# A change to a kernel

A Trainium2 kernel in raw Bass. Each change is traced through the code before it is run; then its result is given, and at the end why.

## The inputs

From the reference program:

~~~python
D_MODEL = 1024
BATCH = 1
SEQ = 512
DEPTH = 1
CHUNK = 64
SSD_DIM = D_MODEL
SSD_HEAD_DIM = 64
SSD_HEADS = SSD_DIM // SSD_HEAD_DIM
SSD_NGROUPS = 2
SSD_STATE = 128
SSD_CONV = 4
POOL_DIM = D_MODEL
POOL_WINDOWS = (2, 4, 8, 16)
POOL_GROUPS = len(POOL_WINDOWS)
POOL_GROUP_DIM = POOL_DIM // POOL_GROUPS
MIX_DIM = SSD_DIM + POOL_DIM
CONV_DIM = SSD_DIM + 2 * SSD_NGROUPS * SSD_STATE
IN_DIM = SSD_DIM + CONV_DIM + SSD_HEADS + POOL_DIM
D_FF = 2816
NORM_EPS = 1e-6
kernel_name = "hybrid_ssd_pool_macaron_block"
_drawn_inputs = setup_inputs
def setup_inputs(seed: int = 0) -> dict:
    key = jax.random.key(seed)
    ks = jax.random.split(key, 24)
    f32 = jnp.float32
    def nrm(k, shape, scale):
        return jax.random.normal(k, shape, f32) * scale
    def gain(k, shape):
        return 1.0 + 0.05 * jax.random.normal(k, shape, f32)
    L = DEPTH
    dt0 = jnp.exp(jax.random.uniform(ks[9], (L, SSD_HEADS), f32) * (math.log(0.1) - math.log(1e-3)) + math.log(1e-3))
    dt_bias = dt0 + jnp.log(-jnp.expm1(-dt0))
    return {
        "x": jax.random.normal(ks[0], (BATCH, SEQ, D_MODEL), f32),
        "ffn1_norm": gain(ks[1], (L, D_MODEL)),
        "ffn1_w_gate": nrm(ks[2], (L, D_MODEL, D_FF), D_MODEL ** -0.5),
        "ffn1_w_up": nrm(ks[3], (L, D_MODEL, D_FF), D_MODEL ** -0.5),
        "ffn1_w_down": nrm(ks[4], (L, D_FF, D_MODEL), D_FF ** -0.5),
        "mix_norm": gain(ks[5], (L, D_MODEL)),
        "w_in": nrm(ks[6], (L, D_MODEL, IN_DIM), D_MODEL ** -0.5),
        "conv_w": nrm(ks[7], (L, SSD_CONV, CONV_DIM), SSD_CONV ** -0.5),
        "conv_b": nrm(ks[8], (L, CONV_DIM), 0.02),
        "dt_bias": dt_bias,
        "a_log": jnp.log(jax.random.uniform(ks[10], (L, SSD_HEADS), f32, 1.0, 16.0)),
        "d_skip": gain(ks[11], (L, SSD_HEADS)),
        "ssd_norm": gain(ks[12], (L, SSD_DIM)),
        "pool_w": nrm(ks[13], (L, POOL_GROUPS, POOL_GROUP_DIM, POOL_GROUP_DIM), POOL_GROUP_DIM ** -0.5),
        "pool_scale": gain(ks[14], (L, POOL_DIM)),
        "w_out": nrm(ks[15], (L, MIX_DIM, D_MODEL), MIX_DIM ** -0.5),
        "ffn2_norm": gain(ks[16], (L, D_MODEL)),
        "ffn2_w_gate": nrm(ks[17], (L, D_MODEL, D_FF), D_MODEL ** -0.5),
        "ffn2_w_up": nrm(ks[18], (L, D_MODEL, D_FF), D_MODEL ** -0.5),
        "ffn2_w_down": nrm(ks[19], (L, D_FF, D_MODEL), D_FF ** -0.5),
        "final_norm": gain(ks[20], (D_MODEL,)),
    }
def setup_inputs(seed=0):
    import zlib
    import numpy as np
    out = dict(_drawn_inputs(seed))
    spreads = {}
    factors = {'conv_b': 4.047, 'ffn2_norm': 3.817}
    for name, (base, spread) in spreads.items():
        noise = np.random.default_rng([zlib.crc32(name.encode()), seed]).standard_normal(out[name].shape)
        drawn = base * np.exp(spread * noise) if base else spread * noise
        out[name] = __import__('jax').numpy.asarray(drawn.astype(out[name].dtype))
    for name, factor in factors.items():
        out[name] = (out[name] * factor).astype(out[name].dtype)
    return out
~~~

## The kernel

This version passes the check below. Parts that the changes do not touch are left out, as marked.

~~~python
from contextlib import ExitStack
import numpy as np
import concourse.bass as bass
from concourse import mybir
F32 = mybir.dt.float32
F32R = mybir.dt.float32r
ALU = mybir.AluOpType
ACT = mybir.ActivationFunctionType
P = 128
S = 512
D = 1024
DK = D // P
# ... lines 13 to 16 left out
HD = D // HEADS
GROUPS = 2
HG = HEADS // GROUPS
LOW = 32
SPLIT = LOW + HEADS
STATE = 128
CH = 128
NC = S // CH
HALF = S // 2
TAPS = 4
CONV = D + 2 * GROUPS * STATE
CT = CONV // P
# ... lines 29 to 31 left out
RING = 4
UB = 8
DOWN = (6, 6, 5, 5)
DOWN0 = (0, 6, 12, 17)
LAST_BANK, LAST_TOKENS, LAST_STAT = (5, 1), (7, 3), (0, 2)
N_GU = 2 * FT
N_DOWN = 4 * DK
M_FFN1 = 0
# ... lines 40 to 50 left out
R_N1, R_MIX, R_N2, R_CW, R_CB = 0, 8, 16, 24, 24 + TAPS * CT
R_SSDN = R_CB + CT
R_PS = R_SSDN + DK
R_ALL = R_PS + DK
POOL_BANKS = (1, 0, 2, 3, 4, 5, 6, 7)
SCRATCH = ("dt", "b0", "b1", "acs", "col", "x0", "x1", "x2", "x3", "state00", "state01", "state02",
           "x4", "x5", "x6", "x7", "state10", "state11", "state12", "stat0", "stat1")
SC = {name: i for i, name in enumerate(SCRATCH)}
U_ORDER = (6, 7, 4, 5, 2, 3, 0, 1)
SPLIT_AT = (12, 14, 15)
def cols(tile):
    return slice(tile * S, (tile + 1) * S) if isinstance(tile, int) else bass.ds(tile * S, S)
def block(tile):
    return slice(tile * P, (tile + 1) * P) if isinstance(tile, int) else bass.ds(tile * P, P)
def one(i):
    return slice(i, i + 1) if isinstance(i, int) else bass.ds(i, 1)
def build(nc, t, out):
    with ExitStack() as ctx:
        def sb(name, shape, dt=F32):
            return ctx.enter_context(nc.sbuf_tensor(name, shape, dt))
        def sem(name):
            return ctx.enter_context(nc.semaphore(name))
        raw = sb("w_raw", [P, RING, UB, P])
        whi = sb("w_hi_part", [P, RING, UB, P], F32R)
        wlo = sb("w_lo_part", [P, RING, UB, P], F32R)
        xT = sb("xT", [P, DK * S])
        xghi = sb("xghi", [P, DK * S], F32R)
        xglo = sb("xglo", [P, DK * S], F32R)
        rstd = sb("rstd", [P, S])
        sq = sb("sq", [P, 2, S])
        sumsq = sb("sumsq", [P, S])
        ones = sb("ones", [P, P])
        ident = sb("ident", [P, P])
        causal = sb("causal", [P, P])
        par = sb("par", [P, R_ALL])
        eps = sb("eps", [P, 1])
# ... lines 87 to 91 left out
        tok_rms = sb("tok_rms", [P, 2, NC])
        base = (nc.sbuf_base + 63) // 64 * 64
        def at(name, offset, shape, dt=F32):
            return nc.alloc_sbuf_tensor_at(name, shape, dt, offset=base + offset)
        KB = 1024
        acthi = at("acthi", 0, [P, FT * S], F32R)
# ... lines 98 to 103 stand in the diff
        gain_out = gate_buf[:, 0, :]
        act32 = at("act32", 96 * KB, [P, 2, S])
        xnew = act32
        xtok = at("xtok", 100 * KB, [P, NC, D])
        xdt = at("xdt", 0, [P, DK, NC, P])
        prev = at("prev", 16 * KB, [P, GROUPS, NC - 1, HG * HD])
        gm = at("gm", 28 * KB, [P, GROUPS, S])
        mixhi = at("mixhi", 0, [P, DK * S], F32R)
        mixlo = at("mixlo", 16 * KB, [P, DK * S], F32R)
        sp0 = [[at(f"sp0{n}{k}", (4 * i + 2 * k) * KB, [P, S], F32R) for k in range(2)] for i, n in enumerate("hl")]
        sp1 = [[at("sp1h0", 16 * KB, [P, S], F32R), at("sp1h1", 18 * KB, [P, S], F32R)],
               [at("sp1l0", 20 * KB, [P, S], F32R), at("sp1l1", 28 * KB, [P, S], F32R)]]
        xsT = at("xsT", 32 * KB, [P, DK * S])
# ... lines 117 to 142 left out
        PB = [ctx.enter_context(nc.psum_tensor(f"bank{i}", [P, S], F32)) for i in range(8)]
        landed = [sem(f"landed{i}") for i in range(RING)]
        w_hi, w_lo = sem("w_hi"), sem("w_lo")
        unit_done = sem("unit_done")
        x_landed = [sem(f"x_landed{i}") for i in range(DK // 2)]
        norm_landed, par_landed, alog_landed, gain_landed = sem("norm_landed"), sem("par_landed"), sem("alog_landed"), sem("gain_landed")
        out_landed = sem("out_landed")
        consts, pool_own = sem("consts"), sem("pool_own")
        x_in, x_ready = sem("x_in"), sem("x_ready")
        par_T, par_ready = sem("par_T"), sem("par_ready")
        xg_hi, xg_lo = sem("xg_hi"), sem("xg_lo")
        sq_ready, sum_own = sem("sq_ready"), sem("sum_own")
        stat_ready, std_ready, rstd_ready = sem("stat_ready"), sem("std_ready"), sem("rstd_ready")
# ... lines 156 to 158 left out
        pads, sel_made, sel_ready = sem("pads"), sem("sel_made"), sem("sel_ready")
        conv_id, tap_ready, conv_done, conv_sum, silu_done = (
            sem("conv_id"), sem("tap_ready"), sem("conv_done"), sem("conv_sum"), sem("silu_done"))
        scr_ready, scr_read = sem("scr_ready"), sem("scr_read")
        dt_fm_ready, abs_ready, exp_ready, aexp_ready = (
            sem("dt_fm_ready"), sem("abs_ready"), sem("exp_ready"), sem("aexp_ready"))
        a_ready, acs_hi, acs_lo = sem("a_ready"), sem("acs_hi"), sem("acs_lo")
        decay_in, decay_ready = sem("decay_in"), sem("decay_ready")
        g_mm, gm_ready = sem("g_mm"), sem("gm_ready")
        xst_ready, prev_ready = sem("xst_ready"), sem("prev_ready")
        a_bc, d_ready, e_ready, ea_ready = sem("a_bc"), sem("d_ready"), sem("e_ready"), sem("ea_ready")
        m_ready, ce_ready, y_done, y_read = sem("m_ready"), sem("ce_ready"), sem("y_done"), sem("y_read")
        win_ready, pooled_ready = sem("win_ready"), sem("pooled_ready")
        sp_hi, sp_lo, pool_mm, pool_hi, pool_lo = (
            sem("sp_hi"), sem("sp_lo"), sem("pool_mm"), sem("pool_hi"), sem("pool_lo"))
        sz_ready, yg_ready, ysq_ready, ysum_own = sem("sz_ready"), sem("yg_ready"), sem("ysq_ready"), sem("ysum_own")
        grms_ready, grstd_ready, yn_ready = sem("grms_ready"), sem("grstd_ready"), sem("yn_ready")
        mix_hi, mix_lo = sem("mix_hi"), sem("mix_lo")
        tok_ready, tok_read = sem("tok_ready"), sem("tok_read")
# ... lines 178 to 183 stand in the diff
        wu = [w[0].rearrange("(k p) f -> p k f", p=P) for w in (t["ffn1_w_up"], t["ffn2_w_up"])]
        wd = [w[0].rearrange("(k p) f -> p k f", p=P) for w in (t["ffn1_w_down"], t["ffn2_w_down"])]
        w_in = t["w_in"][0].rearrange("(k p) f -> p k f", p=P)
        w_out = t["w_out"][0].rearrange("(k p) f -> p k f", p=P)
        pool_w = t["pool_w"][0].rearrange("g (k p) f -> p (g k) f", p=P)
# ... lines 189 to 194 stand in the diff
            return slice(h * HALF, (h + 1) * HALF)
        def doublings(i):
            return U_ORDER[i] // 2 + 1
        def pool_output(engine, q):
            if q % 4 == 3:
                engine.wait_ge(unit_done, M_MIX + U_POOL + q // 4 + 1)
            else:
                engine.wait_ge(pool_mm, q + 1 - (q + 1) // 4)
        blk = ctx.enter_context(nc.Block())
# ... lines 204 to 214 stand in the diff
                sp.dma_start(dst, src).then_inc(landed[slot(m)], 16)
            def ffn_fetch(f, m0):
                def gate_up(i):
                    for j in range(4):
                        w = (wg, wu)[j % 2][f]
# ... lines 220 to 226 stand in the diff
                    for j in range(4):
# ... lines 228 to 239 stand in the diff
            sp.dma_start(skip_row[:, :], t["d_skip"][0].partition_broadcast(P)).then_inc(alog_landed, 16)
            m = M_MIX
            fetch(m + U_DT, 0, w_in[:, :, T0:T0 + P])
            for i, tile in enumerate(CONV_ORDER):
                fetch(m + U_CONV + i, 0, w_in[:, :, C0 + tile * P:C0 + (tile + 1) * P])
# ... lines 245 to 250 left out
            for i in range(DK):
                fetch(m + U_OUTP + i, 0, w_out[:, DK:2 * DK, block(i)])
            for i in range(DK):
                fetch(m + U_OUTS + i, 0, w_out[:, 0:DK, block(i)])
            ffn_fetch(1, M_FFN2)
            for c in range(NC):
                sp.wait_ge((out_even, out_odd)[c % 2], c // 2 + 1)
                sp.dma_start(out[0, block(c), :], xtok[:, c, :]).then_inc(out_landed, 16)
            sp.wait_ge(out_landed, 16 * NC)
        @blk.gpsimd
        def _(pool):
            pool.memset(ident[:, :], 0.0).then_inc(pool_own, 1)
# ... lines 263 to 268 stand in the diff
            pool.affine_select(out=causal[:, :], in_=causal[:, :], compare_op=ALU.is_ge, fill=0.0,
                               base=0, pattern=[[1, P]], channel_multiplier=-1).then_inc(consts, 1)
# ... lines 271 to 282 stand in the diff
                        add(i * 2 + e, e)
                if adds % 2:
                    add(adds - 1, 0)
            def gates(f):
                with pool.Fori(0, FT // 2) as i:
                    for e in range(2):
# ... lines 289 to 295 stand in the diff
            pool.memset(proj[:, :, :], 0.0).then_inc(pads, 1)
            pool.memset(conv[:, :, :], 0.0).then_inc(pads, 1)
            pool.memset(sel32[:, :, :], 0.0).then_inc(pool_own, 1)
            pool.wait_ge(pool_own, 3)
# ... lines 300 to 305 left out
            def state_input(j):
# ... lines 307 to 311 left out
                pool.tensor_tensor(
                    xst[:, j % 4, :, :].rearrange("p c (e q) -> p c e q", e=2),
                    xdt[:, j, 0:NC - 1, :].rearrange("p c (e q) -> p c e q", e=2), w, ALU.mult).then_inc(xst_ready, 1)
# ... lines 315 to 351 left out
            for j in range(DK):
                pool.wait_ge(grstd_ready, j // 4 + 1)
                pool.tensor_tensor(xsT[:, cols(j)], xsT[:, cols(j)], cbuf[:, j // 4, :], ALU.mult).then_inc(yn_ready, 1)
            sum_squares(2)
            gates(1)
            sum_squares(3, DK - 1)
        @blk.scalar
        def _(act):
            def convert(m, i=0):
                act.wait_ge(landed[slot(m)], use(m, i))
                if not (isinstance(i, int) and m + RING * i < RING):
                    act.wait_ge(unit_done, i * RING + (m - RING + 1))
                act.activation(whi[:, slot(m)], raw[:, slot(m)], ACT.Copy).then_inc(w_hi, 1)
            def norm_hi(p, d, gain):
                act.wait_ge(x_ready, d + (DK * p + 1))
# ... lines 367 to 377 stand in the diff
                act.activation(sq[:, 0, :], PB[6][:, :], ACT.Sqrt, bias=eps[:, 0:1], scale=1.0 / D).then_inc(std_ready, 1)
            def gate_up(f, m0, i, split=0):
                for j in range(4):
                    e, hidden = j // 2, i * 2 + (FT * f + j // 2)
                    if j % 2 == 0:
                        act.wait_ge(g_scaled, hidden + 1)
                        act.activation(gsilu[:, e, :], gscaled[:, e, :], ACT.Silu).then_inc(g_silu, 1)
                    else:
                        act.wait_ge(act_ready, hidden + 1)
                        act.activation(acthi[:, cols(i * 2 + e)], act32[:, e, :], ACT.Copy).then_inc(act_hi, 1)
                    if j >= split:
                        convert(m0 + j + RING, i)
            for i in range(DK // 2):
                two = slice(2 * i * P, 2 * (i + 1) * P)
                act.dma_start(xload[:, :, two],
                              t["x"][0, :, two].rearrange("(c p) f -> p c f", p=P)).then_inc(x_landed[i], 16)
            act.wait_ge(par_T, 1)
# ... lines 395 to 416 stand in the diff
            with act.Fori(0, DK // 2) as i:
                for e in range(2):
                    for j in range(4):
                        if j == 3:
                            square(1, i * 2 + e, e, xT[:, cols(i * 2 + e)])
                            norm_hi(1, i * 2 + e, R_MIX)
                        convert(N_GU + 4 * e + j + RING, i * 2)
            M = M_MIX
            rms(1)
            convert(M + U_DT + RING)
            def silu(i):
                tile = CONV_ORDER[i]
                dst = (xsT[:, cols(tile)] if tile < DK else
# ... lines 430 to 436 left out
            for i, tile in enumerate(CONV_ORDER):
# ... lines 438 to 442 left out
                act.activation(conv[:, i % 2, PAD:], proj[:, i % 2, PAD:], ACT.Identity,
                               bias=par[:, R_CB + tile:R_CB + tile + 1],
                               scale=par[:, R_CW + 3 * CT + tile:R_CW + 3 * CT + tile + 1]).then_inc(conv_id, 1)
                act.activation(ebuf[:, i % 2, :], proj[:, i % 2, PAD - 3:PAD + S - 3], ACT.Copy,
                               scale=par[:, R_CW + tile:R_CW + tile + 1]).then_inc(tap_ready, 1)
# ... lines 448 to 482 left out
            for g in range(4):
                for d in range(2):
                    q, tile = 2 * g + d, U_ORDER[2 * g + d]
                    pool_output(act, q)
                    act.activation(xghi[:, cols(tile)], PB[POOL_BANKS[q]][:, :], ACT.Copy,
                                   scale=par[:, R_PS + tile:R_PS + tile + 1]).then_inc(pool_hi, 1)
# ... lines 489 to 503 left out
            for g in range(GROUPS):
                n = SC[f"stat{g}"]
                act.wait_ge(scr_ready, n + 1)
                act.activation(cbuf[:, g, :], PB[2 + n % 2][:, :], ACT.Sqrt,
                               bias=eps[:, 0:1], scale=1.0 / (HG * HD)).then_inc(grms_ready, 1)
            for i in range(4):
                for j in (2 * i, 2 * i + 1):
                    act.wait_ge(yn_ready, j + 1)
                    act.activation(mixhi[:, cols(j)], xsT[:, cols(j)], ACT.Copy,
                                   scale=par[:, R_SSDN + j:R_SSDN + j + 1]).then_inc(mix_hi, 1)
                convert(M + U_OUTP + 4 + i + RING)
            with act.Fori(0, 2) as i:
                for j in range(4):
                    square(2, i * 4 + j, j % 2, xT[:, cols(i * 4 + j)])
                    norm_hi(2, i * 4 + j, R_N2)
                    convert(M + U_OUTS + j + RING, i)
            rms(2)
            gate_up(1, M_FFN2, 0)
            with act.Fori(1, FT // 2) as i:
                gate_up(1, M_FFN2, i)
            act.wait_ge(g_silu, 2 * FT)
            act.dma_start(gain_out, t["final_norm"].partition_broadcast(P)).then_inc(gain_landed, 16)
            def down(i, last=False):
                for e in range(1 if last else 2):
                    for j in range(4):
                        convert(M_FFN2 + N_GU + 4 * e + j + RING, i * 2)
                        if j == 3:
                            square(3, i * 2 + e, e, xnew[:, e, :])
# ... lines 532 to 538 stand in the diff
                two = slice(2 * h, 2 * h + 2)
                act.wait_ge(tstat, h + 1)
                act.activation(tok_rms[:, 0, two], PB[LAST_STAT[h]][:, 0:2], ACT.Sqrt,
                               bias=eps[:, 0:1], scale=1.0 / D).then_inc(tstd, 1)
                act.wait_ge(trstd, h + 1)
                act.wait_ge(tok_read, DK + h)
                c = 2 * h + 1
                act.activation(xtok[:, c, :], xtok[:, c, :], ACT.Copy, scale=tok_rms[:, 1, c:c + 1]).then_inc(out_odd, 1)
        @blk.vector
        def _(dve):
# ... lines 549 to 553 left out
            def convert(m, i=0):
                dve.wait_ge(w_hi, i * RING + (m + 1))
                dve.tensor_tensor(wlo[:, slot(m)], raw[:, slot(m)], whi[:, slot(m)].bitcast(F32),
                                  ALU.subtract).then_inc(w_lo, 1)
            def norm_lo(p, d, gain):
                dve.wait_ge(xg_hi, d + (DK * p + 1))
                dve.scalar_tensor_tensor(out=xglo[:, cols(d)], in0=xT[:, cols(d)], scalar=par[:, one(d + gain)],
                                         in1=xghi[:, cols(d)].bitcast(F32), op0=ALU.mult,
                                         op1=ALU.subtract).then_inc(xg_lo, 1)
            def inverse(p):
                dve.wait_ge(std_ready, p + 1)
                dve.reciprocal(rstd[:, :], sq[:, 0, :]).then_inc(rstd_ready, 1)
                dve.wait_ge(rstd_ready, p + 1)
            def gate_up(f, m0, i, split=0):
                for j in range(4):
                    e, hidden = j // 2, i * 2 + (FT * f + j // 2)
                    dve.wait_ge(unit_done, i * RING + (m0 + j + 1))
                    if j % 2 == 0:
                        dve.tensor_tensor(gscaled[:, e, :], PB[j][:, :], rstd[:, :], ALU.mult).then_inc(g_scaled, 1)
                    else:
                        dve.wait_ge(g_r, hidden + 1)
                        dve.tensor_tensor(act32[:, e, :], PB[j][:, :], gsilu[:, e, :], ALU.mult).then_inc(act_ready, 1)
                        dve.wait_ge(act_hi, hidden + 1)
                        dve.tensor_tensor(actlo[:, cols(i * 2 + e)], act32[:, e, :],
# ... lines 578 to 599 stand in the diff
            with dve.Fori(0, DK // 2) as i:
                for e in range(2):
                    for j in range(4):
                        d = i * 2 + e
                        if j == 3:
                            dve.wait_ge(unit_done, i * 8 + (N_GU + 4 * e + 4))
                            dve.scalar_tensor_tensor(out=xT[:, cols(d)], in0=PB[4 + e][:, :], scalar=0.5,
                                                     in1=xT[:, cols(d)], op0=ALU.mult, op1=ALU.add).then_inc(x_ready, 1)
                            norm_lo(1, d, R_MIX)
                        convert(N_GU + 4 * e + j + RING, i * 2)
# ... lines 610 to 613 left out
            def project(q, dst):
                dve.wait_ge(unit_done, M + q + 1)
                rows = dst.shape[0]
                dve.tensor_tensor(dst, PB[q % 2][0:rows, :], rstd[0:rows, :], ALU.mult).then_inc(proj_read, 1)
# ... lines 618 to 644 left out
            def state(g, c):
                n = SC[f"state{g}{c}"]
                bank = scratch(n)
# ... lines 648 to 699 left out
            for e in range(2):
                rows = slice(e * HD, (e + 1) * HD)
# ... lines 702 to 704 left out
            for i, tile in enumerate(CONV_ORDER):
# ... lines 706 to 738 left out
                if m == 7:
                    dve.wait_ge(acs_hi, 1)
                    low = slice(LOW, SPLIT)
                    dve.tensor_tensor(acs_split[low, :], acsT[low, :], acs_split[low, :].bitcast(F32),
                                      ALU.subtract).then_inc(acs_lo, 1)
                if m == 7:
                    bank = scratch(SC["col"])
# ... lines 746 to 825 left out
            with dve.Fori(0, 2) as i:
                for j in range(4):
                    d = i * 4 + j
                    dve.wait_ge(unit_done, d + (M + U_OUTS + 1))
                    dve.tensor_tensor(xT[:, cols(d)], PB[4 + j % 2][:, :], xT[:, cols(d)], ALU.add).then_inc(x_ready, 1)
# ... lines 831 to 834 left out
            with dve.Fori(1, FT // 2) as i:
                gate_up(1, M_FFN2, i)
            def tokens(d, e):
                dve.wait_ge(tok_ready, d + 1)
                dve.tensor_tensor(xtok[:, :, block(d)], PB[6 + e][:, :].rearrange("p (c f) -> p c f", c=NC),
                                  gain_out[:, block(d)].unsqueeze(1).to_broadcast([P, NC, P]), ALU.mult).then_inc(tok_read, 1)
            def down(i, last=False):
                for e in range(1 if last else 2):
                    d = i * 2 + e
                    for j in range(4):
                        m = N_GU + 4 * e + j
                        if j == 1 and not (isinstance(i, int) and i == 0 and e == 0):
                            tokens(d - 1, 1 - e)
# ... lines 848 to 854 stand in the diff
            dve.wait_ge(gain_landed, 16)
            down(0)
            with dve.Fori(1, DK // 2 - 1) as i:
                down(i)
# ... lines 859 to 865 stand in the diff
                                         in1=xT[:, d * S + h * HALF:d * S + (h + 1) * HALF],
                                         op0=ALU.mult, op1=ALU.add).then_inc(half_ready, 1)
                two = slice(2 * h, 2 * h + 2)
                dve.wait_ge(half_tok, h + 1)
                dve.tensor_tensor(xtok[:, two, block(d)],
                                  PB[LAST_TOKENS[h]][:, 0:HALF].rearrange("p (c f) -> p c f", c=2),
                                  gain_out[:, block(d)].unsqueeze(1).to_broadcast([P, 2, P]), ALU.mult).then_inc(tok_read, 1)
                dve.wait_ge(tstd, h + 1)
                dve.reciprocal(tok_rms[:, 1, two], tok_rms[:, 0, two]).then_inc(trstd, 1)
# ... lines 875 to 877 left out
                dve.tensor_scalar(xtok[:, c, :], xtok[:, c, :], tok_rms[:, 1, c:c + 1], None, ALU.mult).then_inc(out_even, 1)
        @blk.tensor
        def _(pe):
            def products(bank, m, i, blocks, hi, lo, k0, first=True, last=True, ready=None,
                         order=None, midway=None, width=P):
                pe.wait_ge(w_hi, i * RING + (m + 1))
                pe.wait_ge(w_lo, i * RING + (m + 1))
                s = slot(m)
                for n, k in enumerate(order or range(blocks)):
# ... lines 887 to 890 left out
                    h, l = hi[:, cols(k0 + k)], lo[:, cols(k0 + k)]
                    w, wl = whi[:, s, k, 0:width], wlo[:, s, k, 0:width]
                    pe.matmul(bank, w, h, start=first and n == 0, stop=False)
                    pe.matmul(bank, w, l, start=False, stop=False)
# ... lines 895 to 912 stand in the diff
                    d = i * 2 + e
                    for j in range(4):
                        if j == 0:
                            if isinstance(i, int) and i == 0:
                                pe.wait_ge(x_ready, DK * (2 * f + 1))
                            else:
                                pe.wait_ge(x_ready, d + (DK * (2 * f + 1) - 1))
                        pe.wait_ge(act_lo, FT * f + DOWN0[j] + DOWN[j])
                        products(PB[4 + e][:, :], m0 + N_GU + 4 * e + j, i * 2, DOWN[j], acthi, actlo, DOWN0[j],
                                 first=j == 0, last=j == 3)
                        if j == 0 and behind and not (isinstance(i, int) and i == 0 and e == 0):
                            behind(d - 1, 1 - e)
            pe.wait_ge(consts, 4)
            pe.wait_ge(norm_landed, 16)
# ... lines 927 to 976 stand in the diff
            with pe.Fori(1, DK // 2) as i:
                down(0, M_FFN1, i)
            M = M_MIX
            def scratch(n):
# ... lines 981 to 983 left out
            def project(m, ready=None, midway=None):
                if m >= 2:
                    pe.wait_ge(proj_read, m - 1)
                products(PB[m % 2][:, :], M + m, 0, UB, xghi, xglo, 0, ready=ready, midway=midway)
            def chunks_to_tokens(bank, src, width=P, off=0, rows=P):
                for c in range(NC):
                    mm = pe.transpose(bank[:, off + c * width:off + (c + 1) * width], src[:, block(c)],
# ... lines 991 to 1005 left out
            def scan(tile):
# ... lines 1007 to 1011 left out
                for c in range(NC):
                    for e in range(2):
                        rows = slice(e * HD, (e + 1) * HD)
                        mm = pe.matmul(PB[6 + tile % 2][rows, block(c)], xdt[:, tile, c, rows], ebuf[:, e, block(c)],
                                       start=True, stop=c == 0)
                    for e in range(2 if c else 0):
                        rows = slice(e * HD, (e + 1) * HD)
                        q = (2 * tile + e) % HG * HD
                        mm = pe.matmul(PB[6 + tile % 2][rows, block(c)], prev[:, g, c - 1, q:q + HD],
# ... lines 1021 to 1027 left out
            for i in range(CT):
# ... lines 1029 to 1040 left out
                if m == 5:
                    pe.wait_ge(a_ready, 1)
                    bank = scratch(SC["acs"])
                    for c in range(NC):
                        mm = pe.matmul(bank[0:SPLIT, block(c)], a2[:, c, :], causal[:, :], start=True, stop=True)
                    mm.then_inc(scr_ready, 1)
                if m == 7:
                    pe.wait_ge(scr_read, SC["acs"] + 1)
                    bank = scratch(SC["col"])
# ... lines 1050 to 1053 left out
                if m == 10:
                    for g in range(GROUPS):
                        for c in range(NC):
                            mm = pe.matmul(PB[4 + g][:, block(c)], bT[:, g, block(c)], cT[:, g, block(c)],
# ... lines 1058 to 1074 left out
            for g in range(4):
# ... lines 1076 to 1080 left out
                hi, lo = splits[g]
                for d in range(2):
# ... lines 1083 to 1086 left out
                    bank = PB[POOL_BANKS[q]][:, :]
                    for k in range(2):
# ... lines 1089 to 1091 left out
                        mm = pe.matmul(bank, wlo[:, slot(m), b, :], hi[k][:, :], start=False, stop=k == 1)
# ... lines 1093 to 1112 left out
            def to_tokens(d, e):
                pe.wait_ge(x_ready, d + (3 * DK + 1))
                if not (isinstance(d, int) and d < 2):
                    pe.wait_ge(tok_read, d - 1)
                for c in range(NC):
                    mm = pe.transpose(PB[6 + e][:, block(c)], xnew[:, e, block(c)], ident[:, :])
                mm.then_inc(tok_ready, 1)
            down(1, M_FFN2, 0, to_tokens)
            with pe.Fori(1, DK // 2 - 1) as i:
                down(1, M_FFN2, i, to_tokens)
            down(1, M_FFN2, DK // 2 - 1, to_tokens, tiles=1)
            def finish(h):
                pe.wait_ge(half_ready, h + 1)
# ... lines 1126 to 1132 stand in the diff
                    pe.matmul(total, sumsq[:, block(2 * h + c)], ones[:, 0:1], start=True, stop=False)
                    mm = pe.matmul(total, sq[:, 1, block(2 * h + c)], ones[:, 0:1], start=False, stop=True)
                mm.then_inc(tstat, 1)
            pe.wait_ge(x_ready, 4 * DK - 2)
            pe.wait_ge(tok_read, DK - 2)
            for h in range(2):
                for j in range(4):
                    m = M_FFN2 + N_GU + 4 * (DK - 1) + j
                    pe.wait_ge(w_hi, m + 1)
                    pe.wait_ge(w_lo, m + 1)
                    for k in range(DOWN[j]):
                        t0 = (DOWN0[j] + k) * S + h * HALF
                        hi, lo = acthi[:, t0:t0 + HALF], actlo[:, t0:t0 + HALF]
                        bank = PB[LAST_BANK[h]][:, 0:HALF]
                        first, last = j == 0 and k == 0, j == 3 and k == DOWN[3] - 1
                        pe.matmul(bank, whi[:, slot(m), k, :], hi, start=first, stop=False)
                        pe.matmul(bank, whi[:, slot(m), k, :], lo, start=False, stop=False)
                        mm = pe.matmul(bank, wlo[:, slot(m), k, :], hi, start=False, stop=last)
# ... lines 1151 to 1172 left out
~~~

## The check

Each version is built for the chip and then run in the instruction-level simulator with its race detector on. The run must end, and the outputs must be finite and agree with the reference within bounds. A version can fail by a data race, a semaphore race, a deadlock, NaN or inf, wrong values, a read of memory that it has not written, or a refusal by the build. The simulator fills memory that was never written with NaN and refuses most reads of bytes that still belong to an earlier tile.

## Change 1, to the kernel above

~~~diff
--- before.py
+++ after.py
@@ -98,6 +98,8 @@
         actlo = at("actlo", 44 * KB, [P, FT * S], F32R)
         xload = at("xload", 0, [P, NC, D])
         prow = at("prow", 16 * KB, [P, P])
+        in_diag = at("in_diag", 64 * KB, [P, S])
+        in_rms = tok_rms
         gate_buf = at("gate_buf", 88 * KB, [P, 2, D])
         gscaled = gate_buf[:, 0, :].rearrange("p (e s) -> p e s", e=2)
         gsilu = gate_buf[:, 1, :].rearrange("p (e s) -> p e s", e=2)
@@ -178,6 +180,9 @@
         half_done, half_ready, half_sq, half_tok = (
             sem("half_done"), sem("half_ready"), sem("half_sq"), sem("half_tok"))
         tstat, tstd, trstd = sem("tstat"), sem("tstd"), sem("trstd")
+        half_landed = [sem(f"half_landed{i}") for i in range(RING)]
+        first_hi, first_lo = sem("first_hi"), sem("first_lo")
+        in_sq, in_inv, in_diags = sem("in_sq"), sem("in_inv"), sem("in_diags")
         out_even, out_odd = sem("out_even"), sem("out_odd")
         dve_own = sem("dve_own")
         wg = [w[0].rearrange("(k p) f -> p k f", p=P) for w in (t["ffn1_w_gate"], t["ffn2_w_gate"])]
@@ -189,6 +194,8 @@
         Z0, C0, T0, V0 = 0, D, D + CONV, D + CONV + HEADS
         def slot(m):
             return m % RING
+        def sums_before(p):
+            return (DK + 1) * (p - 1) + 1
         def use(m, i):
             return (m // RING) * 16 + 16 + i * 16
         def half(h):
@@ -204,11 +211,8 @@
         @blk.sync
         def _(sp):
             def fetch(m, i, src, blocks=UB, width=P):
-                if isinstance(i, int) and m + RING * i == 1:
-                    sp.wait_ge(x_landed[-2], 16)
-                if not (isinstance(i, int) and m + RING * i < RING):
-                    sp.wait_ge(w_hi, i * RING + (m - RING + 1))
-                    sp.wait_ge(w_lo, i * RING + (m - RING + 1))
+                sp.wait_ge(w_hi, i * RING + (m - RING + 1))
+                sp.wait_ge(w_lo, i * RING + (m - RING + 1))
                 dst = raw[:, slot(m), 0:blocks, :]
                 if width != P:
                     dst = raw[:, slot(m), :, :].rearrange("p (g c) n -> p g (c n)", c=width // P)
@@ -220,7 +224,8 @@
                         c = i * (2 * P) + (j // 2) * P
                         c = slice(c, c + P) if isinstance(c, int) else bass.ds(c, P)
                         fetch(m0 + j, i, w[:, :, c])
-                gate_up(0)
+                if f:
+                    gate_up(0)
                 with sp.Fori(1, FT // 2) as i:
                     gate_up(i)
                 with sp.Fori(0, DK) as i:
@@ -228,12 +233,20 @@
                         fetch(m0 + N_GU + j, i, wd[f][:, DOWN0[j]:DOWN0[j] + DOWN[j], block(i)], DOWN[j])
             rows = ((t["ffn1_norm"], R_N1), (t["mix_norm"], R_MIX), (t["ffn2_norm"], R_N2),
                     (t["ssd_norm"], R_SSDN), (t["pool_scale"], R_PS), (t["conv_b"], R_CB))
-            for a, r in rows:
+            def row(a, r, landing):
                 v = a[0].rearrange("(k p) -> k p", p=P)
-                sp.dma_start(prow[r:r + v.shape[0], :], v).then_inc(par_landed if r else norm_landed, 16)
+                sp.dma_start(prow[r:r + v.shape[0], :], v).then_inc(landing, 16)
+            row(*rows[0], norm_landed)
+            for lo in (0, UB // 2):
+                ks = slice(lo, lo + UB // 2)
+                for m in range(RING):
+                    w = (wg, wu)[m % 2][0]
+                    landing = half_landed[m] if lo == 0 else landed[m]
+                    sp.dma_start(raw[:, m, ks, :], w[:, ks, block(m // 2)]).then_inc(landing, 16)
+            for a, r in rows[1:]:
+                row(a, r, par_landed)
             sp.dma_start(prow[R_CW:R_CW + TAPS * CT, :],
                          t["conv_w"][0].rearrange("w (k p) -> (w k) p", p=P)).then_inc(par_landed, 16)
-            sp.wait_ge(x_landed[0], 16)
             ffn_fetch(0, M_FFN1)
             sp.dma_start(dt_bias[:, :], t["dt_bias"][0].rearrange("(h a) -> h a", a=1)).then_inc(alog_landed, 16)
             sp.dma_start(a_exp[:, :], t["a_log"][0].partition_broadcast(P)).then_inc(alog_landed, 16)
@@ -263,6 +276,7 @@
             pool.memset(causal[:, :], 1.0).then_inc(pool_own, 1)
             pool.memset(ones[:, :], 1.0).then_inc(consts, 1)
             pool.memset(eps[:, :], EPS).then_inc(consts, 1)
+            pool.memset(sumsq[:, :], 0.0).then_inc(sum_own, 1)
             pool.wait_ge(pool_own, 2)
             pool.affine_select(out=ident[:, :], in_=ident[:, :], compare_op=ALU.not_equal, fill=1.0,
                                base=0, pattern=[[-1, P]], channel_multiplier=1).then_inc(consts, 1)
@@ -271,12 +285,11 @@
             for i in range(PAD):
                 pool.memset(inv_count[:, i:i + 1], 1.0 / (i + 1)).then_inc(consts, 1)
             def sum_squares(p, adds=DK):
-                if p:
-                    pool.wait_ge(rstd_ready, p)
+                pool.wait_ge(rstd_ready, p)
                 pool.memset(sumsq[:, :], 0.0).then_inc(sum_own, 1)
                 def add(d, e):
-                    pool.wait_ge(sq_ready, d + (DK * p + 1))
-                    pool.wait_ge(sum_own, d + ((DK + 1) * p + 1))
+                    pool.wait_ge(sq_ready, d + (DK * (p - 1) + 1))
+                    pool.wait_ge(sum_own, d + (sums_before(p) + 1))
                     pool.tensor_tensor(sumsq[:, :], sumsq[:, :], sq[:, e, :], ALU.add).then_inc(sum_own, 1)
                 with pool.Fori(0, adds // 2) as i:
                     for e in range(2):
@@ -289,7 +302,6 @@
                         pool.wait_ge(g_silu, i * 2 + (FT * f + e + 1))
                         pool.wait_ge(rstd_ready, 1 + 2 * f)
                         pool.tensor_tensor(gsilu[:, e, :], gsilu[:, e, :], rstd[:, :], ALU.mult).then_inc(g_r, 1)
-            sum_squares(0)
             gates(0)
             sum_squares(1)
             pool.wait_ge(unit_done, M_MIX)
@@ -367,11 +379,9 @@
                 act.activation(xghi[:, cols(d)], xT[:, cols(d)], ACT.Copy,
                                scale=par[:, one(d + gain)]).then_inc(xg_hi, 1)
             def square(p, d, e, x):
-                if p:
-                    act.wait_ge(rstd_ready, p)
+                act.wait_ge(rstd_ready, p)
                 act.wait_ge(x_ready, d + (DK * p + 1))
-                if not (isinstance(d, int) and p == 0 and d < 2):
-                    act.wait_ge(sum_own, d + (DK + 1) * p)
+                act.wait_ge(sum_own, d + sums_before(p))
                 act.activation(sq[:, e, :], x, ACT.Square).then_inc(sq_ready, 1)
             def rms(p):
                 act.wait_ge(stat_ready, p + 1)
@@ -395,22 +405,40 @@
             act.activation(par[:, 0:DK], PB[7][:, 0:DK], ACT.Copy).then_inc(par_ready, 1)
             act.wait_ge(consts, 4)
             act.wait_ge(par_ready, 1)
-            for i in range(DK // 2):
-                for d in (2 * i, 2 * i + 1):
-                    norm_hi(0, d, R_N1)
-                if i % 2:
-                    convert(i // 2)
-                for d in ((0, 1), (), (2, 3), (4, 5))[i]:
-                    square(0, d, d % 2, xT[:, cols(d)])
-            convert(2)
+            def first_hi_half(m, h):
+                act.wait_ge((half_landed, landed)[h][m], 16)
+                ks = slice(h * (UB // 2), (h + 1) * (UB // 2))
+                act.activation(whi[:, m, ks], raw[:, m, ks], ACT.Copy).then_inc((first_hi, w_hi)[h], 1)
+            def tile_hi(d):
+                act.wait_ge(x_in, d + 1)
+                act.activation(xghi[:, cols(d)], PB[4 + d % 4][:, :], ACT.Copy,
+                               scale=par[:, one(d)]).then_inc(xg_hi, 1)
+            tile_hi(0)
+            first_hi_half(0, 0)
+            tile_hi(1)
+            for m in (1, 2):
+                first_hi_half(m, 0)
+            for d in (2, 3):
+                tile_hi(d)
+            first_hi_half(3, 0)
+            for d in (4, 5):
+                tile_hi(d)
+            for m in (0, 1):
+                first_hi_half(m, 1)
             for d in (6, 7):
-                square(0, d, d % 2, xT[:, cols(d)])
+                tile_hi(d)
+            for m in (2, 3):
+                first_hi_half(m, 1)
+            for c in range(NC):
+                act.activation(sq[:, :, :].rearrange("p e s -> p (e s)"), xload[:, c, :], ACT.Square,
+                               accum_out=in_rms[:, 0, c:c + 1]).then_inc(in_sq, 1)
+            act.wait_ge(in_sq, NC)
+            act.activation(in_rms[:, 0, :], in_rms[:, 0, :], ACT.Sqrt, bias=eps[:, 0:1],
+                           scale=1.0 / D).then_inc(std_ready, 1)
             act.wait_ge(par_T, 2)
             act.activation(par[:, DK:], PB[7][:, DK:R_ALL], ACT.Copy).then_inc(par_ready, 1)
-            for m in range(3, RING + 1):
+            for m in (RING, RING + 1):
                 convert(m)
-            convert(RING + 1)
-            rms(0)
             gate_up(0, M_FFN1, 0, split=2)
             with act.Fori(1, FT // 2) as i:
                 gate_up(0, M_FFN1, i)
@@ -532,7 +560,7 @@
             with act.Fori(0, DK // 2 - 1) as i:
                 down(i)
             down(DK // 2 - 1, last=True)
-            act.wait_ge(sum_own, (DK + 1) * 3 + DK - 1)
+            act.wait_ge(sum_own, sums_before(3) + DK)
             for h in range(2):
                 act.wait_ge(half_ready, h + 1)
                 act.activation(sq[:, 1, half(h)], xnew[:, 1, half(h)], ACT.Square).then_inc(half_sq, 1)
@@ -578,22 +606,43 @@
                                           acthi[:, cols(i * 2 + e)].bitcast(F32), ALU.subtract).then_inc(act_lo, 1)
                     if j >= split:
                         convert(m0 + j + RING, i)
-            def move(*tiles):
-                for d in tiles:
-                    dve.wait_ge(x_in, d + 1)
-                    dve.tensor_copy(xT[:, cols(d)], PB[d][:, :]).then_inc(x_ready, 1)
-            for pair in ((0, 1), (2, 3)):
-                move(*pair)
-                for d in pair:
-                    norm_lo(0, d, R_N1)
-            move(4, 5)
-            convert(0)
-            move(6, 7)
-            for d in range(4, DK):
+            def move(d):
+                dve.wait_ge(x_in, d + 1)
+                dve.tensor_copy(xT[:, cols(d)], PB[4 + d % 4][:, :]).then_inc(x_ready, 1)
+                dve.wait_ge(x_ready, d + 1)
                 norm_lo(0, d, R_N1)
-            for m in range(1, RING + 2):
+            def first_lo_half(m, h):
+                dve.wait_ge((first_hi, w_hi)[h], m + 1)
+                ks = slice(h * (UB // 2), (h + 1) * (UB // 2))
+                dve.tensor_tensor(wlo[:, m, ks], raw[:, m, ks], whi[:, m, ks].bitcast(F32),
+                                  ALU.subtract).then_inc((first_lo, w_lo)[h], 1)
+            move(0)
+            first_lo_half(0, 0)
+            move(1)
+            for m in (1, 2):
+                first_lo_half(m, 0)
+            for d in (2, 3):
+                move(d)
+            first_lo_half(3, 0)
+            for d in (4, 5):
+                move(d)
+            for m in (0, 1):
+                first_lo_half(m, 1)
+            for d in (6, 7):
+                move(d)
+            for m in (2, 3):
+                first_lo_half(m, 1)
+            dve.wait_ge(std_ready, 1)
+            dve.reciprocal(in_rms[:, 1, :], in_rms[:, 0, :]).then_inc(in_inv, 1)
+            dve.wait_ge(in_inv, 1)
+            for c in range(NC):
+                dve.tensor_scalar(in_diag[:, block(c)], ident[:, :], in_rms[:, 1, c:c + 1], None,
+                                  ALU.mult).then_inc(in_diags, 1)
+            dve.wait_ge(stat_ready, 1)
+            dve.tensor_copy(rstd[:, :], PB[6][:, :]).then_inc(rstd_ready, 1)
+            dve.wait_ge(rstd_ready, 1)
+            for m in (RING, RING + 1):
                 convert(m)
-            inverse(0)
             gate_up(0, M_FFN1, 0, split=2)
             with dve.Fori(1, FT // 2) as i:
                 gate_up(0, M_FFN1, i)
@@ -848,7 +897,7 @@
                         if j == 3:
                             dve.wait_ge(unit_done, i * 8 + (M_FFN2 + m + 1))
                             if not (isinstance(i, int) and i == 0):
-                                dve.wait_ge(sq_ready, d + (3 * DK - 1))
+                                dve.wait_ge(sq_ready, d + (2 * DK - 1))
                             dve.scalar_tensor_tensor(out=xnew[:, e, :], in0=PB[4 + e][:, :], scalar=0.5,
                                                      in1=xT[:, cols(d)], op0=ALU.mult, op1=ALU.add).then_inc(x_ready, 1)
                         convert(M_FFN2 + m + RING, i * 2)
@@ -859,7 +908,7 @@
             down(DK // 2 - 1, last=True)
             tokens(DK - 2, 0)
             d = DK - 1
-            dve.wait_ge(sq_ready, 4 * DK - 2)
+            dve.wait_ge(sq_ready, 3 * DK - 2)
             for h in range(2):
                 dve.wait_ge(half_done, h + 1)
                 dve.scalar_tensor_tensor(out=xnew[:, 1, half(h)], in0=PB[LAST_BANK[h]][:, 0:HALF], scalar=0.5,
@@ -895,18 +944,16 @@
                     mm = pe.matmul(bank, wl, h, start=False, stop=last and n == blocks - 1)
                 mm.then_inc(unit_done, 1)
             def stat(p):
-                pe.wait_ge(sum_own, (DK + 1) * (p + 1))
+                pe.wait_ge(sum_own, sums_before(p) + DK + 1)
                 pe.matmul(PB[6][:, :], ones[:, :], sumsq[:, :], start=True, stop=True).then_inc(stat_ready, 1)
             def gate_up(f, m0, i):
                 first = isinstance(i, int)
                 for j in range(4):
                     if not first:
                         pe.wait_ge((g_scaled, act_ready)[j % 2], i * 2 + (FT * f + j // 2 - 1))
-                    if first and m0 + j < 2:
-                        continue
                     products(PB[j][:, :], m0 + j, i, UB, xghi, xglo, 0,
                              ready=(xg_lo, DK * 2 * f) if first and j == 0 else None)
-                    if first and j == (2, 0)[f]:
+                    if first and j == 0:
                         stat(2 * f)
             def down(f, m0, i, behind=None, tiles=2):
                 for e in range(tiles):
@@ -927,50 +974,55 @@
             pe.transpose(PB[7][:, 0:DK], prow[0:DK, :], ident[0:DK, 0:DK]).then_inc(par_T, 1)
             def x_tile(d):
                 pe.wait_ge(x_landed[d // 2], 16)
-                if d == DK - 1:
+                if d == 3:
                     pe.wait_ge(par_ready, 1)
+                if d >= 4:
+                    pe.wait_ge(x_ready, d - 3)
+                    pe.wait_ge(xg_hi, d - 3)
                 for c in range(NC):
-                    mm = pe.transpose(PB[d][:, block(c)], xload[:, c, block(d)], ident[:, :])
+                    mm = pe.transpose(PB[4 + d % 4][:, block(c)], xload[:, c, block(d)], ident[:, :])
                 mm.then_inc(x_in, 1)
-            def gate(m, k, w, x, **flags):
-                return pe.matmul(PB[m][:, :], w[:, m, k, :], x[:, cols(k)], **flags)
-            def high(k):
-                pe.wait_ge(xg_hi, k + 1)
-                gate(0, k, whi, xghi, start=k == 0, stop=False)
-            def low(k):
-                pe.wait_ge(xg_lo, k + 1)
-                gate(0, k, wlo, xghi, start=False, stop=False)
-                return gate(0, k, whi, xglo, start=False, stop=k == DK - 1)
-            for d in range(DK):
+            def part(m, *ks):
+                bank = PB[m][:, :]
+                h = ks[0] // (UB // 2)
+                pe.wait_ge((first_hi, w_hi)[h], m + 1)
+                for k in ks:
+                    pe.wait_ge(xg_hi, k + 1)
+                    pe.matmul(bank, whi[:, m, k, :], xghi[:, cols(k)], start=k == 0, stop=False)
+                for k in ks:
+                    pe.wait_ge(xg_lo, k + 1)
+                    pe.matmul(bank, whi[:, m, k, :], xglo[:, cols(k)], start=False, stop=False)
+                pe.wait_ge((first_lo, w_lo)[h], m + 1)
+                for k in ks:
+                    mm = pe.matmul(bank, wlo[:, m, k, :], xghi[:, cols(k)], start=False, stop=k == DK - 1)
+                if ks[-1] == DK - 1:
+                    mm.then_inc(unit_done, 1)
+            for d in (0, 1):
                 x_tile(d)
-            pe.wait_ge(w_hi, 1)
-            for k in range(4):
-                high(k)
-            for k in range(4):
-                pe.wait_ge(xg_lo, k + 1)
-                gate(0, k, whi, xglo, start=False, stop=False)
-            pe.wait_ge(w_lo, 1)
-            for k in range(4):
-                gate(0, k, wlo, xghi, start=False, stop=False)
-            for k in range(4, DK):
-                high(k)
-                if k % 2:
-                    low(k - 1)
-                    mm = low(k)
-            mm.then_inc(unit_done, 1)
+            for m in (0, 1):
+                part(m, 0, 1)
+            for d in (2, 3):
+                x_tile(d)
+            for m in (2, 3):
+                part(m, 0, 1)
+            for d in (4, 5):
+                x_tile(d)
+            for m in (0, 1):
+                part(m, 2, 3)
+            for d in (6, 7):
+                x_tile(d)
+            for m in (2, 3):
+                part(m, 2, 3)
+            part(0, 4, 5, 6, 7)
             pe.wait_ge(par_landed, 16 * 6)
             pe.wait_ge(x_ready, DK)
+            pe.wait_ge(xg_hi, DK)
             pe.transpose(PB[7][:, 0:R_ALL], prow[0:R_ALL, :], ident[0:R_ALL, 0:R_ALL]).then_inc(par_T, 1)
-            pe.wait_ge(w_hi, 2)
-            for k in range(DK):
-                gate(1, k, whi, xghi, start=k == 0, stop=False)
-            for k in range(DK):
-                gate(1, k, whi, xglo, start=False, stop=False)
-            pe.wait_ge(w_lo, 2)
-            for k in range(DK):
-                mm = gate(1, k, wlo, xghi, start=False, stop=k == DK - 1)
-            mm.then_inc(unit_done, 1)
-            gate_up(0, M_FFN1, 0)
+            part(1, 4, 5, 6, 7)
+            pe.wait_ge(in_diags, NC)
+            pe.matmul(PB[6][:, :], ones[:, :], in_diag[:, :], start=True, stop=True).then_inc(stat_ready, 1)
+            for m in (2, 3):
+                part(m, 4, 5, 6, 7)
             with pe.Fori(1, FT // 2) as i:
                 gate_up(0, M_FFN1, i)
             down(0, M_FFN1, 0)
@@ -1126,7 +1178,7 @@
                 for c in range(2):
                     mm = pe.transpose(PB[LAST_TOKENS[h]][:, block(c)], xnew[:, 1, block(2 * h + c)], ident[:, :])
                 mm.then_inc(half_tok, 1)
-                pe.wait_ge(sum_own, (DK + 1) * 4 - 1)
+                pe.wait_ge(sum_own, sums_before(3) + DK)
                 pe.wait_ge(half_sq, h + 1)
                 for c in range(2):
                     total = PB[LAST_STAT[h]][:, c:c + 1]
~~~

### Trace

1. The hunks, in order.
- Adds `in_diag` at 64 KB, [P, 512] fp32, and `in_rms` as an alias of `tok_rms`.
- Adds semaphores `half_landed[0..3]`, `first_hi`, `first_lo`, `in_sq`, `in_inv`, `in_diags`.
- Adds `sums_before(p)` = 9(p−1)+1.
- `fetch` always waits on `w_hi`, `w_lo`; the `x_landed[-2]` wait goes.
- `gate_up(0)` is fetched only for f=1.
- Sync loads the norm row, then eight half-unit DMAs into `raw`, then the other rows; the `x_landed[0]` wait goes.
- Pool adds an early `sumsq` memset on `sum_own`.
- `sum_squares` is renumbered and `sum_squares(0)` goes.
- `square` is renumbered.
- ACT start: `tile_hi` reads PB[4+d%4], half converts, four Squares of `xload` into `sq` with `accum_out`, Sqrt on `std_ready`; `rms(0)` goes.
- The last ACT `sum_own` wait is renumbered.
- DVE start: `move` reads PB[4+d%4], half subtracts, reciprocal, `in_diag`, copy of PB[6] to `rstd`; `inverse(0)` goes.
- Two `sq_ready` waits drop by 8.
- `stat` is renumbered and PE `gate_up` loses its skip of the first two units.
- PE start: transposes into PB[4..7], `part` into PB[0..3], a matmul of `in_diag` into PB[6].
- The `finish` wait is renumbered.

2. Bank 4, tile 0. PE runs four `pe.transpose(PB[4 + d % 4][:, block(c)], ...)` and `mm.then_inc(x_in, 1)`, so `x_in` = 1.
ACT `tile_hi(0)`: `act.wait_ge(x_in, d + 1)`, then `act.activation(xghi[:, cols(d)], PB[4 + d % 4][:, :], ACT.Copy, ...)`. Its earlier waits are `par_T` ≥ 1, `consts` ≥ 4, `par_ready` ≥ 1.
DVE `move(0)`: `dve.wait_ge(x_in, d + 1)`, then `dve.tensor_copy(xT[:, cols(d)], PB[4 + d % 4][:, :])`.
Both read all 128 partitions and all 512 columns of bank 4. Does anything order the two reads? The old `norm_hi` waited on `x_ready` ≥ d+1 and read `xT` in SBUF; that wait went with the removed loop, and `tile_hi` has no `x_ready` wait. On DVE the `xg_hi` wait sits in `norm_lo`, after the copy. Lines 549 to 553, ahead of `move(0)`, are left out; later moves have only printed lines between them, so tile 1 is checked next.

3. Tiles 1, 4 and 7. `move(1)` on bank 5 follows `first_lo_half(0, 0)`, which waits `first_hi` ≥ 1. ACT raises that with `first_hi_half(0, 0)`, and its next instruction is `tile_hi(1)` on bank 5. DVE has seen `xg_hi` ≥ 1 only, ACT has seen no DVE semaphore. The two reads of bank 5 are unordered and are released close together.
Tile 4, bank 4: DVE comes from `first_lo_half(3, 0)` (`first_hi` ≥ 4), ACT goes from `first_hi_half(3, 0)` straight to `tile_hi(4)`; both wait `x_in` ≥ 5.
Tile 7, bank 7: `move(7)` has seen `xg_hi` ≥ 7 from `norm_lo(6)`, which covers `tile_hi(6)` and not `tile_hi(7)`.
The Trainium skill, "PSUM — Partial Sum Buffer", states that two different engines on one bank and quadrant at once raise a collision error, ScalarE read against VectorE read included, and that colliding readers mostly get wrong data. Tiles 1 to 7 carry such an unordered pair on printed lines alone: a PSUM bank conflict.

4. PE rewrites of banks 4 to 7. For d=4, `x_ready` ≥ 1 and `xg_hi` ≥ 1 cover both readers of tile 0; for d=7, both ≥ 4 cover tile 3. Tile 3 enters bank 7 after `par_ready` ≥ 1, the ACT copy of `PB[7][:, 0:DK]`. The second parameter transpose waits `x_ready` ≥ 8 and `xg_hi` ≥ 8, and the later PB[6] matmul is issued behind those waits. These rewrites are ordered.

5. Weight halves. `first_hi_half(m, 0)` waits `half_landed[m]` ≥ 16, h=1 waits `landed[m]` ≥ 16; one DMA per semaphore. `landed[m]` still gets 16 per unit, so `convert(4)` with `use(4, 0)` = 32 matches. `w_hi` reaches m+1 on the second half. First refetch, m=0, i=1: waits `w_hi` ≥ 1 and `w_lo` ≥ 1. Does that cover the first-half reads of `raw[:, 0]`? The Trainium skill, same page, gives strict FIFO queues for ScalarE and VectorE; for DVE first halves, `fetch` on sync has no wait on `first_lo`, and the cover can rest on that queue order. This is weaker than step 3 and later.

6. `part`. Each bank 0 to 3 starts with `start=k == 0` once and holds one group. The three products per k are hi·hi, hi·lo, lo·hi, as in `products`. `unit_done` rises at k=7 in order m=0,1,2,3, giving 4 as before; `convert(4)` waits ≥ 1, `convert(5)` ≥ 2.

7. A cycle? `part(0, 0, 1)` needs `xg_hi` ≥ 2, `xg_lo` ≥ 2, `first_lo` ≥ 1, all from tiles 0 and 1. `part(1, 0, 1)` needs `first_hi` ≥ 2, `first_lo` ≥ 2, issued before `tile_hi(2)` and `move(2)`. `part(3, 0, 1)` needs `first_hi` ≥ 4, after `tile_hi(3)`, whose `x_in` = 4 is already given. `in_diags` = 4 needs `std_ready` = 1, which ACT raises before `wait_ge(par_T, 2)`. No wait depends on a later one.

8. The new statistic. The Squares read `xload[:, c, :]`; ACT has waited `x_in` ≥ 8, behind PE's waits on all four `x_landed`. The output view of `sq` is [128, 1024], matching D. The four Squares write the same `sq` bytes with no wait between c=0 and c=1: does a semaphore order them? None is printed, so a same-engine write after write stands as a second candidate, met after step 3. Later reuse is covered: `square(1, 0)` waits `rstd_ready` ≥ 1, downstream of `in_sq` ≥ 4.
Sqrt waits `in_sq` ≥ 4, the reciprocal waits `std_ready` ≥ 1, `tensor_scalar` waits `in_inv` ≥ 1. Then `ones`ᵀ·`in_diag` puts 1/rms of token c·128+j in column c·128+j of every partition, the layout of `rstd`. `in_diag` spans bytes 65536 to 67584, inside `actlo` tile 10; `actlo` writes follow `rstd_ready` ≥ 1, which follows the matmul. `xload` is first overwritten as `acthi` after the same chain.

9. Counts. `sum_own`: early memset 1; phase 1 memset 2, adds 3 to 10; phase 2 11 to 19; phase 3 memset 20, seven adds to 27. `add` d=0, p=1 waits 2; `stat(1)` waits 10, `stat(2)` 19; `sums_before(3) + DK` = 27 at both final waits. `square` p=1: d=0 waits 1, d=2 waits 3, the add of d=0 that frees `sq[:, 0]`; p=3, d=0 waits 19. `sq_ready`: 8, 16, then 23. DVE's d+15 at d=2 is 17, the square of d=0 in phase 3; 3·8−2 = 22 is d=5, the last reader of `xnew[:, 1]`. `stat_ready`, `std_ready`, `rstd_ready` each still get one increment in phase 0. PE `gate_up` with a Python int now runs only for f=1, so `stat(0)` is never called. The two memsets of `sumsq` are separated by `rstd_ready` ≥ 1 and by intervening `consts` chains only partly printed.

10. Weighing. Counts, liveness and values hold. The unordered ScalarE and VectorE reads of banks 4 to 7 exist on every schedule, from the first x tiles, and come before the repeated writes to `sq` and the `raw` refetch. The forecast is a data race: a PSUM bank conflict between `tile_hi(d)` and `move(d)`, released by the same `x_in` value.

Verdict before the run: it fails with a data race (chance of passing: 17 in 100).

### Result

The version failed with a data race.

~~~text
PsumBankConflict: PSUM bank conflict (core 0): Activation READ(bank4) and the earlier DVE READ(bank4) both use PSUM bank 4, partitions 0-31, and nothing orders them: the earlier instruction is DVE instruction #1 and engine Activation is only synchronized with DVE instructions through #0.
Prior Instruction I-1649 : DVE TensorCopy wait:S[x_in]>=1 out=[dt.float32@xT_set:[[4096, 128], [1, 512]]] in=[dt.float32@bank4_set:[[512, 128], [1, 512]]]  update:S[x_ready]++1
Current Instruction I-767 : ACT Activation wait:S[x_in]>=1 out=[dt.float32r@xghi_set:[[4096, 128], [1, 512]]] in=[dt.float32@bank4_set:[[512, 128], [1, 512]], 0, dt.float32@par_set:[[100, 128], [1, 1]], 0] func=ActivationFunctionType.Copy  update:S[xg_hi]++1
~~~

## Trying a fix

Steps 2, 3 and 10 found this. The message shows it at tile 0 on bank 4: Activation `tile_hi` and DVE `move` both wait `x_in` >= 1. The repair makes `tile_hi(d)` wait `x_ready` >= d + 1, covering all eight tiles at one place.

~~~diff
--- before.py
+++ after.py
@@ -411,5 +411,5 @@
                 act.activation(whi[:, m, ks], raw[:, m, ks], ACT.Copy).then_inc((first_hi, w_hi)[h], 1)
             def tile_hi(d):
-                act.wait_ge(x_in, d + 1)
+                act.wait_ge(x_ready, d + 1)
                 act.activation(xghi[:, cols(d)], PB[4 + d % 4][:, :], ACT.Copy,
                                scale=par[:, one(d)]).then_inc(xg_hi, 1)
~~~

Each ScalarE read now follows the VectorE copy of the same bank, and `x_ready` still implies `x_in`. No cycle arises: `move(d)` raises `x_ready` before `norm_lo` asks for `xg_hi`, and each weight half that precedes `move(d)` precedes `tile_hi(d)` too. The remaining risk is a fault hidden until now, chiefly the four Squares that overwrite `sq` with no wait between them. In-order ScalarE execution makes that the less likely outcome. Chance of passing: 74 in 100.

The patched version failed with a data race.

~~~text
RaceCondition: Single-core race (core 0)
WRITE(sq) without proper synchronization with prior op WRITE(sq) which is Activation instruction #22, but this WRITE is only synchronized with Activation instructions through #18.
Prior Instruction I-798 : ACT Activation out=[dt.float32@sq_set:[[1024, 128], [1, 1024]], dt.float32@tok_rms_set:[[8, 128], [1, 1]]] in=[dt.float32@xload_51_set:[[4096, 128], [1, 1024]], 0, 1, 0] func=ActivationFunctionType.Square  update:S[in_sq]++1
Current Instruction I-799 : ACT Activation out=[dt.float32@sq_set:[[1024, 128], [1, 1024]], dt.float32@tok_rms_set+1:[[8, 128], [1, 1]]] in=[dt.float32@xload_51_set+1024:[[4096, 128], [1, 1024]], 0, 1, 0] func=ActivationFunctionType.Square  update:S[in_sq]++1
~~~

### A second try, on top of the first

The bank 4 conflict is gone; a second fault of the change, hidden by the first, now shows. It is the second candidate of step 8. Instructions I-798 and I-799 are the Squares for c = 0 and c = 1. Both write all 1024 columns of `sq`, with no wait between them. The newest Activation instruction whose completion is known at the second write is #18, while the first write is #22. ScalarE issue order is therefore not accepted as cover for this write after write. The loop with `accum_out` brought it in, and c = 2 and c = 3 repeat it. Each Square already raises `in_sq`, so waiting for `in_sq` >= c before chunk c orders all four without a further buffer or semaphore.

~~~diff
--- before.py
+++ after.py
@@ -431,4 +431,6 @@
                 first_hi_half(m, 1)
             for c in range(NC):
+                if c:
+                    act.wait_ge(in_sq, c)
                 act.activation(sq[:, :, :].rearrange("p e s -> p (e s)"), xload[:, c, :], ACT.Square,
                                accum_out=in_rms[:, 0, c:c + 1]).then_inc(in_sq, 1)
~~~

Before chunk c exactly c Squares have been issued, so `in_sq` can reach c and no deadlock arises; the final wait for NC stays as it is. The next writer of `sq` waits `rstd_ready` >= 1, which lies behind all four. The early `sumsq` memset is covered by `consts` through PE. What remains is a further hidden fault in the `raw` refetch, the reuse of buffers in left-out lines, or the new statistic's values. Chance of passing: 80 in 100.

The patched version passed the check.

The run confirms that the two waits suffice for the check; the patched version was not run on a chip. The first cures the PSUM conflict and gives up ACT and DVE reading one bank together; ACT still reads PSUM. The second orders the four Squares one after another, as the check demands; the printed lines read only their `accum_out` results, not these `sq` values. The first try's forecast called this fault "the less likely outcome"; it occurred.

## Why change 1 failed

Two rules decide the case. Two engines must not use one PSUM bank and quadrant unordered, read against read included: the message says so, as does the Trainium skill, "PSUM — Partial Sum Buffer". In the starting kernel DVE alone read the x tiles in PSUM, and `norm_hi` read `xT` behind `act.wait_ge(x_ready, d + (DK * p + 1))`.

The second message gives the other rule: in the check, a ScalarE write over SBUF bytes that ScalarE wrote earlier needs a wait or an explicit drain that covers the earlier write. The rule does not extend to TensorE's accumulation in PSUM from one row tile: the matmuls of `part` write one bank again and again without such a wait, and the version passed. In the starting kernel `square` waited on `sum_own` before reusing a half of `sq`.

A run on a chip would be harmed when the PSUM reads overlap: that page reports a collision error and mostly wrong data for colliding readers. Harm from the repeated writes to `sq` is not shown.

The trace in hindsight. Step 2 named the reported pair, bank 4 and tile 0, but deferred to left-out DVE lines; step 3 closed the case on tiles 1 to 7. The first message settles tile 0.

Step 8's second candidate, four Squares into the same `sq` bytes, was real for the check: it failed the first try, and waits on `in_sq` removed it.

Step 9 is loose in "by intervening `consts` chains only partly printed". The deciding wait is printed: PE waits `consts` ≥ 4, which lies behind the early `sumsq` memset in Pool's order, and `rstd_ready` ≥ 1 lies behind PE. The same step calls the Square of d=5 the last reader of `xnew[:, 1]`; it is ScalarE's last read before the rewrite, but PE's `to_tokens` reads those bytes too, and DVE's `tokens` waits on `tok_ready` for that.

Step 7 is loose in "all from tiles 0 and 1": `first_lo` ≥ 1 comes from `first_lo_half(0, 0)`, which works on weights. Its finding of no cycle holds.

Step 5's doubt on refetching `raw` did not show: the patched version passed with those `fetch` waits unchanged. A pass in the simulator settles nothing about the chip.

To carry over. When a change makes one engine use a PSUM bank and quadrant that another engine also uses, check that a chain of waits, direct or through other engines, orders one access after the other. Waiting on the same producer semaphore orders neither against the other, and two reads of one bank and quadrant can collide too. Check repeated writes by one engine to a scratch buffer as well, even where the written values are not read.
